# A change to a kernel

A Trainium2 kernel in raw Bass. Each change is traced through the code before it is run; then its result is given, and at the end why.

## The inputs

From the reference program:

~~~python
D_MODEL = 1024
BATCH = 1
SEQ = 1024
DEPTH = 2
DEC_BATCH = 8
DEC_SEQ = 1
PAST_LEN = 1024
PAGE_SIZE = 128
N_MIXERS = 2
N_CONV_LAYERS = (DEPTH + 1) // 2
N_ATTN_LAYERS = DEPTH // 2
CONV_WIDTH = 31
N_HEADS = 16
N_KV_HEADS = 4
HEAD_DIM = D_MODEL // N_HEADS
GROUP = N_HEADS // N_KV_HEADS
ROT_DIM = HEAD_DIM // 4
ROPE_THETA = 500000.0
WINDOW = 128
BLOCK = 128
D_FF = 11 * D_MODEL // 4
FFN_CONV_WIDTH = 3
EPS = 1e-6
kernel_name = "hybrid_conformer_conv_swa_sink_convffn_step"
_drawn_inputs = setup_inputs
def setup_inputs(seed: int = 0) -> dict:
    key = jax.random.key(seed)
    ks = jax.random.split(key, 26)
    def nrm(k, shape, scale=1.0):
        return jax.random.normal(k, shape, jnp.float32) * scale
    buf = min(WINDOW, PAST_LEN)
    qkv_w = (N_HEADS + 2 * N_KV_HEADS) * HEAD_DIM
    return {
        "x_prompt": nrm(ks[0], (BATCH, SEQ, D_MODEL)),
        "x_sample": nrm(ks[1], (DEC_BATCH, DEC_SEQ, D_MODEL)),
        "state_conv": nrm(ks[2], (N_CONV_LAYERS, DEC_BATCH, CONV_WIDTH - 1, D_MODEL), 0.5),
        "cache_k": nrm(ks[3], (N_ATTN_LAYERS, DEC_BATCH, buf, N_KV_HEADS, HEAD_DIM)),
        "cache_v": nrm(ks[4], (N_ATTN_LAYERS, DEC_BATCH, buf, N_KV_HEADS, HEAD_DIM)),
        "state_ffn": nrm(ks[5], (DEPTH, DEC_BATCH, FFN_CONV_WIDTH - 1, D_FF)),
        "norm_mix": 1.0 + nrm(ks[6], (DEPTH, D_MODEL), 0.01),
        "norm_ffn": 1.0 + nrm(ks[7], (DEPTH, D_MODEL), 0.01),
        "norm_final": 1.0 + nrm(ks[8], (D_MODEL,), 0.01),
        "conv_w_pw1": nrm(ks[9], (N_CONV_LAYERS, D_MODEL, 2 * D_MODEL), D_MODEL ** -0.5),
        "conv_b_pw1": nrm(ks[10], (N_CONV_LAYERS, 2 * D_MODEL), 0.01),
        "conv_w_dw": nrm(ks[11], (N_CONV_LAYERS, CONV_WIDTH, D_MODEL), CONV_WIDTH ** -0.5),
        "conv_b_dw": nrm(ks[12], (N_CONV_LAYERS, D_MODEL), 0.01),
        "conv_ln_g": 1.0 + nrm(ks[13], (N_CONV_LAYERS, D_MODEL), 0.01),
        "conv_ln_b": nrm(ks[14], (N_CONV_LAYERS, D_MODEL), 0.01),
        "conv_w_pw2": nrm(ks[15], (N_CONV_LAYERS, D_MODEL, D_MODEL), D_MODEL ** -0.5),
        "conv_b_pw2": nrm(ks[16], (N_CONV_LAYERS, D_MODEL), 0.01),
        "attn_w_qkv": nrm(ks[17], (N_ATTN_LAYERS, D_MODEL, qkv_w), D_MODEL ** -0.5),
        "attn_sinks": nrm(ks[18], (N_ATTN_LAYERS, N_HEADS), 0.5),
        "attn_w_o": nrm(ks[19], (N_ATTN_LAYERS, N_HEADS * HEAD_DIM, D_MODEL), (N_HEADS * HEAD_DIM) ** -0.5),
        "ffn_w_in": nrm(ks[20], (DEPTH, D_MODEL, 2 * D_FF), D_MODEL ** -0.5),
        "ffn_w_dw": nrm(ks[21], (DEPTH, FFN_CONV_WIDTH, D_FF), FFN_CONV_WIDTH ** -0.5),
        "ffn_b_dw": nrm(ks[22], (DEPTH, D_FF), 0.01),
        "ffn_w_down": nrm(ks[23], (DEPTH, D_FF, D_MODEL), D_FF ** -0.5),
    }
def setup_inputs(seed=0):
    import zlib
    import numpy as np
    out = dict(_drawn_inputs(seed))
    spreads = {}
    factors = {'norm_mix': 4.711,
     'norm_ffn': 5.08,
     'norm_final': 34.863,
     'conv_b_pw1': 5.357,
     'conv_b_dw': 4.128,
     'conv_ln_g': 7.02,
     'conv_ln_b': 8.0,
     'conv_b_pw2': 4.699,
     'attn_sinks': 64.0,
     'ffn_b_dw': 8.0}
    for name, (base, spread) in spreads.items():
        noise = np.random.default_rng([zlib.crc32(name.encode()), seed]).standard_normal(out[name].shape)
        drawn = base * np.exp(spread * noise) if base else spread * noise
        out[name] = __import__('jax').numpy.asarray(drawn.astype(out[name].dtype))
    for name, factor in factors.items():
        out[name] = (out[name] * factor).astype(out[name].dtype)
    return out
~~~

## The kernel

This version passes the check below. Parts that the changes do not touch are left out, as marked.

~~~python
from contextlib import ExitStack, contextmanager
import numpy as np
import concourse.bass as bass
from concourse import mybir
F32 = mybir.dt.float32
F32R = mybir.dt.float32r
ALU = mybir.AluOpType
ACT = mybir.ActivationFunctionType
AX = mybir.AxisListType.X
P = 128
D = 1024
KT = D // P
# ... lines 13 to 17 left out
BANK = 512
NB = SEQ // P
F = 2816
FT = F // P
# ... lines 22 to 32 left out
HT = T // 2
QC = HT // 2
KP = KT // 2
ND = 2
NU = 7
FA = FT - ND
UA = NU * FA
MGROUPS = [(4 * g, min(4 * g + 4, FT)) for g in range((FT + 3) // 4)]
UB = KT * len(MGROUPS)
UL = UA + UB
MM_BEFORE = [28, 100]
# ... lines 44 to 108 left out
def build(nc, a):
    ctx = ExitStack()
    with ctx:
# ... lines 112 to 122 left out
        MD = nc.dram_tensor("mid_spill", (FT, P, T), F32, kind="Internal").ap()
        with ExitStack() as s:
            WF = sb("WF", [P, 2, 2, D], F32, s)
        W = sb("W", [P, 2, 2, D], F32R)
        RAW = sb("RAW", [P, 2, D])
        CST = sb("CST", [P, NCONST])
        PAR = sb("PAR", [P, NPAR, KT])
        FPAR = sb("FPAR", [P, 2 * NFR, FT])
# ... lines 131 to 147 left out
        GKEEP = sb("GKEEP", [P, 2, FT, 2 + NS])
# ... lines 149 to 203 left out
        S2W, RAWX = WK[:, 2, HT:HT + BANK], WK[:, 3, 0:BANK]
# ... lines 205 to 215 left out
        def z_slot(f):
            return 0 if (f - ND) % 2 == 0 else 3
        V_SLOT, Y_SLOT = 1, 2
        def unit(part, n, t=W):
            return t[:, n % 4 // 2, part, n % 2 * BANK:(n % 2 + 1) * BANK]
        def quad(l, f, i):
            if i < 3:
                return i, 32 * (l * (FA + UB // 4) + f - ND + 1)
            if (f - ND) % 2 == 0:
                return 3, 32 * (l * (FA // 2 + UB // 4) + (f - ND) // 2 + 1)
            return 4, 32 * (l * (FA // 2) + (f - ND) // 2 + 1)
        def down_quad(l, u):
            q = (0, 2, 1, 3)[u % 4]
            before = FA if q < 3 else FA // 2
            return q, 32 * ((l + 1) * before + l * (UB // 4) + u // 4 + 1)
        def raw_quad(q):
            return RAWX if q == 4 else RAW[:, q // 2, q % 2 * BANK:(q % 2 + 1) * BANK]
# ... lines 233 to 273 left out
        s_mm = sem("dense_done")
# ... lines 275 to 322 left out
        s_q = [sem(f"raw_quarter_loaded{q}") for q in range(5)]
        s_us = sem("weight_sum_ready")
        s_uh = sem("weight_unit_hi")
        s_ul = sem("weight_unit_ready")
        s_ud = sem("product_done")
# ... lines 328 to 393 left out
        HEADS, KV_READY, KV_ROWS = 2 + 2 * KT, 5, 2
        ROW_DMAS, HIST_DMAS, TAP_DMAS = 8, 2, 5
        XBANKS = (1, 4, 2, 5, 6, 7, 1, 4, 2, 5, 6, 7, 2, 5, 6, 7)
        GAINS, TAPS = R_DW * KT, (NPAR - R_DW) * KT
        FROWS = ACC2[:, 0:7 * P].rearrange("p (t n) -> p t n", t=7)
        ROWS = WK[:, 0, 0:4 * P].rearrange("p (t n) -> p t n", t=4)
        XUNITS = [(half, m) for half in range(2) for m in range(KT)]
        def X_PS(u):
            return PS[:, XBANKS[u], :]
        def x_half(t, u):
            half, m = XUNITS[u]
            return t[:, m, half * BANK:(half + 1) * BANK]
        STORES = 13
        s_late_dmas = [0]
        block = ctx.enter_context(nc.Block())
        @block.sync
        def _(sp):
            ready = Count()
            n = [0]
            def load(src_halves, slot):
                if n[0] >= 2:
                    sp.wait_ge(s_w, ready.at(1))
                n[0] += 1
                for h, src in enumerate(src_halves):
                    dst = RAW[h * HD:(h + 1) * HD, slot, :]
                    dst = dst.rearrange("p (k n) -> p k n", k=src.shape[-2])
                    sp.dma_start(dst, src).then_inc(s_raw[slot], 16)
                ready.n += 1
            def halves(w, col):
                return [w[h * HD:(h + 1) * HD, :, bass.ds(col, P)] for h in range(2)]
            w_quads = [a["ffn_w_in"][l].rearrange("(j o p) n -> o p j n", o=2, p=P) for l in range(2)]
            def quarter(signal, q, src):
                for h in range(2):
                    dst = raw_quad(q)[h * HD:(h + 1) * HD, 0:src.shape[1] * P].rearrange("p (k n) -> p k n", k=src.shape[1])
                    sp.dma_start(dst, src[h * HD:(h + 1) * HD]).then_inc(signal, 16)
            def in_quarter(l, f, i):
                q, _ = quad(l, f, i)
                col = f * P + (F if i >= 2 else 0)
                quarter(s_q[q], q, w_quads[l][i % 2, :, :, col:col + P])
            def down_quarter(l, u):
                lo, hi = MGROUPS[u // KT]
# ... lines 435 to 442 stand in the diff
                    sp.wait_ge(s_ul, l * UL + UA + u - 3)
                m = u % KT
                quarter(s_q[q], q, w_dn[l][:, lo:hi, m * P:(m + 1) * P])
            def store_mid(l, f):
                sp.wait_ge(s_m, l * FT + f + 1)
                sp.dma_start(MD[f], MM).then_inc(s_md, 16)
            def load_mid(l, g):
                if g == 0:
                    sp.wait_ge(s_ud, l * UA + UA - NU + 3)
                elif g < 3:
                    sp.wait_ge(s_ud, (l + 1) * UA)
                else:
                    sp.wait_ge(s_mm, MM_BEFORE[l] + KT * (g - 2 if g < 5 else g - 1))
                lo, hi = MGROUPS[g]
                sp.wait_ge(s_md, 16 * (l * FT + hi))
                for t in range(hi - lo):
                    done = l * len([1 for b, e in MGROUPS if e - b > t]) + g
                    if done:
                        sp.wait_ge(s_ml[t], 16 * done)
                    sp.dma_start(MFR[mid_group(g)][:, t, 1, :], MD[lo + t]).then_inc(s_ml[t], 16)
            def gate_rows_out(l):
                sp.wait_ge(s_gkt, 3 * (l + 1))
                sp.dma_start(a["new_ffn_prompt"][l, 0], GROWS[0:2, 0:F]).then_inc(s_gks, 16)
                sp.dma_start(a["new_ffn_sample"][l, :, 1, :], GROWS[2:2 + NS, 0:F]).then_inc(s_gks, 16)
            MM = WK[:, 6, 0:T]
            def ffn(l):
                for f in range(ND):
                    load(halves(w_in[l], f * P), 0)
                    load(halves(w_in[l], f * P + F), 1)
                sp.wait_ge(s_w, ready.at(1))
                in_quarter(l, ND, 0)
                in_quarter(l, ND, 1)
                store_mid(l, 0)
                sp.wait_ge(s_w, ready.at())
                in_quarter(l, ND, 2)
                in_quarter(l, ND, 3)
                sp.wait_ge(s_sum, 2 if l == 0 else 4)
                in_quarter(l, ND + 1, 3)
                store_mid(l, 1)
# ... lines 482 to 490 stand in the diff
                        in_quarter(l, f + 2, 3)
                    store_mid(l, f)
                for u in range(4):
                    down_quarter(l, u)
                load_mid(l, 0)
                store_mid(l, FT - 1)
                for g in range(len(MGROUPS)):
                    if g + 1 < len(MGROUPS):
                        load_mid(l, g + 1)
                    if g == 2:
                        gate_rows_out(l)
                        if l == 0:
                            sp.dma_start(WK[:, 7:9, 0:T], a["const_rope"].rearrange("p (a n) -> p a n", a=2)).then_inc(s_tab, 16)
                    for m in range(KT):
                        u = g * KT + m + 4
                        if u < UB:
                            down_quarter(l, u)
                sp.wait_ge(s_ul, (l + 1) * UL)
            def relay_in(i):
                sp.wait_ge(s_gs, i + 1)
                for g in range(NGR):
                    if i > 0:
                        sp.wait_ge(s_td, NGR * (i - 1) + g + 1)
                    for r in range(NPH):
                        dst = PB[r * PCH:(r + 1) * PCH, :, g, PAD:PAD + SPP].bitcast(F32)
                        src = GS[g * PCH:(g + 1) * PCH, :, (NPH - 1 - r) * SPP:(NPH - r) * SPP].bitcast(F32)
                        sp.dma_start(dst, src).then_inc(s_in[g], 16)
            def last_rows_out():
                for g in range(NGR):
                    sp.wait_ge(s_ev, NGR * (KT - 1) + g + 1)
                    for r in range(NPH // 2):
                        sp.dma_start(conv_rows(KT - 1, g, r), CP[r * PCH:(r + 1) * PCH, g, :]).then_inc(s_out, 16)
            def prompt(half, first, last):
                for b in range(first, last):
                    sp.dma_start(XIN[:, b, :], a["x_prompt"][0, b * P:(b + 1) * P, :]).then_inc(s_x[half], 16)
            def stacked(base, src, signal):
                done, count = 0, src.shape[0]
                while done < count:
                    row = base + done
                    n = min(count - done, P - row % P)
                    sp.dma_start(FROWS[row % P:row % P + n, row // P, :], src[done:done + n]).then_inc(signal, 16)
                    done += n
# ... lines 533 to 548 left out
            for l in range(2):
                b = l * NFR
                stacked((b + FR_W) * FT, a["ffn_w_dw"][l].rearrange("k (f p) -> (k f) p", p=P), s_late)
                stacked((b + FR_B) * FT, a["ffn_b_dw"][l:l + 1].rearrange("k (f p) -> (k f) p", p=P), s_late)
                stacked((b + FR_ST) * FT, a["state_ffn"][l].rearrange("b k (f p) -> (b k f) p", p=P), s_late)
# ... lines 554 to 613 left out
                    sp.wait_ge(s_ya, n_ // 2 + 1)
                sp.dma_start(a["y_prompt"][0, n_ * P:(n_ + 1) * P, :], YOUT[:, n_, :]).then_inc(s_st, 16)
            sp.wait_ge(s_trr, yr.next())
            sp.dma_start(a["y_sample"][:, 0, :], WK[0:NS, 7, 0:D]).then_inc(s_st, 16)
            sp.wait_ge(s_cks, 16 * 2)
            sp.wait_ge(s_gks, 16 * 4)
            sp.wait_ge(s_st, 16 * STORES)
        @block.gpsimd
        def _(pool):
            started, ready, hi = Count(), Count(), Count()
            raw = [Count(), Count()]
            def split(slot, per, free):
                pool.wait_ge(s_raw[slot], raw[slot].next(per))
                if free:
                    pool.wait_ge(s_wstart, started.at())
                started.n += 1
                halve(slot)
            def halve(slot):
                pool.sem_inc(s_go, 1)
                nc.gpsimd.tensor_copy(W[:, slot, 0, :], RAW[:, slot, :]).then_inc(s_hi, hi.up())
                pool.wait_ge(s_hi, hi.at())
                nc.gpsimd.tensor_tensor(W[:, slot, 1, :], RAW[:, slot, :],
                                                  W[:, slot, 0, :].bitcast(F32), ALU.subtract).then_inc(s_w, ready.up())
            def stretch(count, per=32):
                with turns(pool, 0, count // 2, {started: 2, ready: 2, hi: 2, raw[0]: per, raw[1]: per}):
                    split(0, per, True)
                    split(1, per, True)
            def ffn_units(l):
                split(0, 32, True)
                split(1, 32, True)
                split(0, 32, True)
                split(1, 32, True)
                for f in range(ND, FT):
                    if f == ND:
                        units_head(l, f)
                    units_tail(l, f)
                    if f + 1 < FT:
                        units_head(l, f + 1)
                for u in range(UB):
                    down_unit(l, u)
            def minus_hi(l, f, i, src):
# ... lines 655 to 690 stand in the diff
                q, landed = down_quad(l, u)
                pool.wait_ge(s_q[q], landed)
                if u < 4:
                    pool.wait_ge(s_ud, (l + 1) * UA + u - 3)
                else:
                    pool.wait_ge(s_mm, MM_BEFORE[l] + u - 3)
                nc.gpsimd.tensor_copy(unit(0, u)[:, 0:n], raw_quad(q)[:, 0:n]).then_inc(s_uh, 1)
                pool.wait_ge(s_uh, l * UL + UA + u + 1)
                nc.gpsimd.tensor_tensor(unit(1, u)[:, 0:n], raw_quad(q)[:, 0:n], unit(0, u)[:, 0:n].bitcast(F32),
                                        ALU.subtract).then_inc(s_ul, 1)
            def after_units(l):
                pool.wait_ge(s_mm, MM_BEFORE[l] + UB - 2)
                split(0, 32, True)
                pool.wait_ge(s_mm, MM_BEFORE[l] + UB)
                split(1, 32, True)
            nc.gpsimd.memset(COEF[:, :, :], 0.0).then_inc(s_cz, 1)
            split(0, 32, False)
            split(1, 32, True)
            def add_conv(i):
                pool.wait_ge(s_d, i + 1)
                if i == 0:
                    nc.gpsimd.tensor_copy(ACC, CONV[:, 0, :]).then_inc(s_cs, 1)
                    pool.wait_ge(s_sqc, 1)
                    nc.gpsimd.tensor_copy(ACC2[:, :], SQC).then_inc(s_cs, 1)
                    return
                pool.wait_ge(s_cs, 2 * i)
                nc.gpsimd.tensor_tensor(ACC, ACC, CONV[:, i, :], ALU.add).then_inc(s_cs, 1)
                pool.wait_ge(s_sqc, i + 1)
                nc.gpsimd.tensor_tensor(ACC2[:, :], ACC2[:, :], SQC, ALU.add).then_inc(s_cs, 1)
            split(0, 32, True)
            split(1, 32, True)
            for i in range(2, KT):
                split(0, 32, True)
                split(1, 32, True)
                if i == 3:
                    add_conv(0)
                if i >= 3:
                    add_conv(i - 2)
            split(0, 32, True)
            pool.wait_ge(s_raw[1], raw[1].next(32))
            pool.wait_ge(s_td, NGR * (KT - 2) + 1)
# ... lines 732 to 747 left out
        def attention_dve(dve, finish_last_tile, heads_lo):
# ... lines 749 to 756 left out
            def keys_lo(p):
                dve.wait_ge(s_kvh, kvh.next(2 if p == 0 else 1))
                v.tensor_tensor(KR[:, 1, p, P:PADK], WK[:, K_TILE[p], 0:T], KR[:, 0, p, P:PADK].bitcast(F32),
                                        ALU.subtract).then_inc(s_kv, own.up())
# ... lines 761 to 764 left out
            def values_lo():
                v.memset(VR[:, :, 0, :].bitcast(F32), 0.0).then_inc(s_kv, own.up())
                dve.wait_ge(s_kvh, kvh.next(2))
                v.tensor_tensor(VR[:, 1, 1:NB + 1, :].rearrange("p (a b) n -> p a (b n)", b=2), PS[:, 4:8, :],
                                        VR[:, 0, 1:NB + 1, :].rearrange("p (a b) n -> p a (b n)", b=2).bitcast(F32),
                                        ALU.subtract).then_inc(s_kv, own.up())
# ... lines 771 to 774 left out
            def q_lo(n, p):
                dve.wait_ge(s_qh, qh.next())
                v.tensor_tensor(QS[:, p, 1, :].rearrange("p (g n) -> p g n", g=GROUP),
                                       QA[:, p, :, n * P:(n + 1) * P],
                                       QS[:, p, 0, :].rearrange("p (g n) -> p g n", g=GROUP).bitcast(F32), ALU.subtract).then_inc(s_qs, qs.up())
            def stats(n, p, b):
# ... lines 781 to 788 left out
                v.tensor_tensor(by_half(SMALL[:, b, 2, :]), by_half(SMALL[:, b, 1, :]), nsink, ALU.subtract).then_inc(s_nm, nm.up())
            def norm(n, p, b):
                dve.wait_ge(s_ex, ex.next())
                v.tensor_tensor(SMALL[:, b, 5, :], SMALL[:, b, 3, :], SMALL[:, b, 4, :], ALU.add).then_inc(s_small, small.up())
                dve.wait_ge(s_small, small.at())
                v.reciprocal(SMALL[:, b, 6, :], SMALL[:, b, 5, :]).then_inc(s_pd, pn.up())
            def probs_lo():
                dve.wait_ge(s_pth, pth.next())
                v.tensor_tensor(PT[:, 1], PS[:, 4:6, :], PT[:, 0].bitcast(F32), ALU.subtract).then_inc(s_ptl, ptl.up())
# ... lines 798 to 853 left out
            v.tensor_tensor(sn, sn, neg, ALU.add).then_inc(s_small, small.up())
            dve.wait_ge(s_small, small.at())
            v.tensor_tensor(sw, sw, wide(neg), ALU.add).then_inc(s_svx, svx.up())
            dve.wait_ge(s_sa, sa.next())
            v.tensor_reduce(den, sbw, mybir.AxisListType.XY, ALU.add).then_inc(s_small, small.up())
            dve.wait_ge(s_small, small.at())
            v.tensor_tensor(den, den, es, ALU.add).then_inc(s_small, small.up())
            dve.wait_ge(s_small, small.at())
            v.tensor_tensor(den, den, sn, ALU.add).then_inc(s_small, small.up())
# ... lines 863 to 890 left out
        def _(dve):
# ... lines 892 to 896 left out
            sums, root, rec, bc, bcr = (Count() for _ in range(5))
# ... lines 898 to 900 left out
            def split_lo(m, x, gain=None):
                dve.wait_ge(s_hh, hh.next())
                if gain is None:
                    v.tensor_tensor(htile(1, m), x, htile(0, m).bitcast(F32), ALU.subtract).then_inc(s_h, h.up())
                else:
                    v.scalar_tensor_tensor(htile(1, m), x, gain, htile(0, m).bitcast(F32),
                                                 ALU.mult, ALU.subtract).then_inc(s_h, h.up())
            def add_square(o):
                dve.wait_ge(s_sq, sq.next())
                dve.wait_ge(s_acc, acc.at())
                v.tensor_tensor(ACC, ACC, SQ[o], ALU.add).then_inc(s_acc, acc.up())
            def clear_acc():
                if sums.due():
                    dve.wait_ge(s_sum, sums.at())
# ... lines 915 to 918 left out
            def norm_scale():
                sums.n += 1
# ... lines 921 to 928 left out
            def x_add(m, s, bias=None):
                dve.wait_ge(s_mm, mm.next())
                x = chunks(tile(X, m))
                if bias is None:
                    v.tensor_tensor(x, side(s), x, ALU.add).then_inc(s_pr, pr.up())
                else:
                    v.scalar_tensor_tensor(x, side(s), bias, x, ALU.add, ALU.add).then_inc(s_pr, pr.up())
# ... lines 936 to 969 left out
            def first_samples():
# ... lines 971 to 975 left out
                v.tensor_tensor(H[:, 1, :, SEQ:T], xs, H[:, 0, :, SEQ:T].bitcast(F32), ALU.subtract).then_inc(s_xs, 1)
            for u, (half, m) in enumerate(XUNITS):
                dve.wait_ge(s_hh, hh.next())
                lo = v.scalar_tensor_tensor(x_half(H[:, 1], u), X_PS(u), par(m, R_MIX), x_half(H[:, 0], u).bitcast(F32),
                                            ALU.mult, ALU.subtract)
# ... lines 981 to 987 left out
            def first_square(m):
                dve.wait_ge(s_sq, m + 1)
                if acc.due():
                    dve.wait_ge(s_acc, acc.at())
                    v.tensor_tensor(ACC, ACC, SQ[m % 2], ALU.add).then_inc(s_acc, acc.up())
                else:
                    v.tensor_tensor(ACC, SQ[0], SQ[1], ALU.add).then_inc(s_acc, acc.up())
# ... lines 995 to 1015 left out
            def conv_samples(i):
# ... lines 1017 to 1023 left out
                v.tensor_reduce(TM[:, 240:248], TM[:, 0:240].rearrange("p (b k) -> p b k", b=NS), AX, ALU.add).then_inc(s_v, own.up())
                dve.wait_ge(s_v, own.at())
                v.scalar_tensor_tensor(TM[:, 248:256], GL[:, SEQ:T], par(i, R_DW + HIST), TM[:, 240:248],
                                            ALU.mult, ALU.add).then_inc(s_v, own.up())
                dve.wait_ge(s_v, own.at())
                v.tensor_scalar(by_phase(CONV[:, i, :])[:, :, SPP:TPP], phases(TM[:, 248:256]), par(i, R_BDW), None,
                                ALU.add).then_inc(s_smp, 1)
            def shift_tile(i):
                dve.wait_ge(s_out, 16 * NGR * NPH * (i + 1))
                dve.wait_ge(s_smp, i + 1)
                v.tensor_tensor(CONV[:, i, :], CONV[:, i, :], M0, ALU.subtract).then_inc(s_d, 1)
# ... lines 1035 to 1040 left out
            def ffn_parameters():
# ... lines 1042 to 1044 left out
                v.tensor_copy(flat[:, 4 * P:2 * NFR * FT], PS[:, 7, 0:2 * NFR * FT - 4 * P]).then_inc(s_trr, trr.up())
            def glu_lo(i):
# ... lines 1047 to 1050 left out
                v.tensor_tensor(GS[:, 1, 0:SEQ].rearrange("p (r n) -> p r n", r=NPH), phases(GL[:, 0:SEQ]),
                                GS[:, 0, 0:SEQ].rearrange("p (r n) -> p r n", r=NPH).bitcast(F32), ALU.subtract).then_inc(s_gs, 1)
            def lag_tables():
# ... lines 1054 to 1058 left out
                v.tensor_tensor(COEFL[:, :, :].rearrange("p a b -> p (a b)"), table, rounded.bitcast(F32),
                                ALU.subtract).then_inc(s_v, own.up())
# ... lines 1061 to 1068 left out
            for i in range(KT):
                dve.wait_ge(s_mm, mm.next())
# ... lines 1071 to 1080 left out
                else:
# ... lines 1082 to 1084 left out
                    dve.wait_ge(s_mm, mm.next())
# ... lines 1086 to 1090 left out
                v.scalar_tensor_tensor(GL, TA, par(i, R_B1), SIG, ALU.add, ALU.mult).then_inc(s_glu, 1)
# ... lines 1092 to 1126 left out
            v.scalar_tensor_tensor(TOK[:, 0, 0:NB], PS[:, 4, 0:NB], 1.0 / D, TOK[:, 0, 0:NB], ALU.mult, ALU.subtract)
            v.scalar_tensor_tensor(TOK[0:NS, 0, NB:NB + 1], PS[0:NS, 4, NB:NB + 1], 1.0 / D, TOK[0:NS, 0, NB:NB + 1],
                                   ALU.mult, ALU.subtract).then_inc(s_var, 1)
            dve.wait_ge(s_mu, 1)
            def centred(m):
                v.tensor_tensor(CONV[:, m, :], CONV[:, m, :], MU, ALU.subtract).then_inc(s_cg, 1)
# ... lines 1133 to 1143 left out
            for m in range(KT):
# ... lines 1145 to 1149 left out
                v.tensor_tensor(H[:, 1, m, :], LNOUT[m % 3], H[:, 0, m, :].bitcast(F32), ALU.subtract).then_inc(s_h, h.up())
# ... lines 1151 to 1157 left out
            def ffn(l):
                base = l * NFR
                def gate(s, f):
                    dve.wait_ge(s_mm, mm.next())
# ... lines 1162 to 1166 left out
                    v.scalar_tensor_tensor(t, GB[:, 1:1 + SEQ], fpar(f, base + FR_W + 1), t, ALU.mult, ALU.add).then_inc(s_v, own.up())
                    dve.wait_ge(s_v, own.at())
                    v.scalar_tensor_tensor(t, GB[:, 0:SEQ], fpar(f, base + FR_W), t, ALU.mult, ALU.add).then_inc(s_v, own.up())
                    sample_taps(f)
                def sample_taps(f):
# ... lines 1172 to 1174 left out
                    v.scalar_tensor_tensor(t, st[:, 1, :], fpar(f, base + FR_W + 1), t, ALU.mult, ALU.add).then_inc(s_v, own.up())
                    dve.wait_ge(s_v, own.at())
                    v.scalar_tensor_tensor(t, st[:, 0, :], fpar(f, base + FR_W), t, ALU.mult, ALU.add).then_inc(s_gc, gc.up())
                def value(s):
                    dve.wait_ge(s_silu, silu.next())
                    dve.wait_ge(s_mm, mm.next())
# ... lines 1181 to 1186 left out
                def operand_sums(j):
                    e, o = 2 * j, 2 * j + 1
                    first, second = slice(0, HT), slice(HT, T)
                    ge, go = par(e, R_FFN + l), par(o, R_FFN + l)
                    v.tensor_tensor(T1F[:, j, :], X[:, e, second], X[:, e, first], ALU.subtract).then_inc(s_ts, ts.up())
                    dve.wait_ge(s_ta, ta.next())
                    v.scalar_tensor_tensor(T3F[:, j, :], X[:, o, second], go, T2F[:, j, :], ALU.mult, ALU.subtract).then_inc(s_ts, ts.up())
                    dve.wait_ge(s_ts, ts.at())
                    v.scalar_tensor_tensor(T2F[:, j, :], X[:, e, first], ge, T3F[:, j, :], ALU.mult, ALU.add).then_inc(s_ts, ts.up())
                    dve.wait_ge(s_th, th.next())
                    v.scalar_tensor_tensor(T1L[:, j, :], T1F[:, j, :], ge, T1H[:, j, :].bitcast(F32), ALU.mult, ALU.subtract).then_inc(s_tl, 1)
                    dve.wait_ge(s_th, th.next())
                    v.tensor_tensor(T3L[:, j, :], T3F[:, j, :], T3H[:, j, :].bitcast(F32), ALU.subtract).then_inc(s_tl, 1)
                    dve.wait_ge(s_th, th.next())
                    v.tensor_tensor(T2L[:, j, :], T2F[:, j, :], T2H[:, j, :].bitcast(F32), ALU.subtract).then_inc(s_tl, 1)
                def last_operand_sum(j):
                    e, o = 2 * j, 2 * j + 1
                    if j == 0:
                        dve.wait_ge(s_mm, MM_BEFORE[l])
                    out = HF[:, 1, e, HT:T]
                    dve.wait_ge(s_tl, 16 * l + 3 * j + 3)
                    v.tensor_tensor(out, T2H[:, j, :].bitcast(F32), T2L[:, j, :].bitcast(F32), ALU.add).then_inc(s_v, own.up())
                    dve.wait_ge(s_v, own.at())
                    v.scalar_tensor_tensor(out, X[:, o, 0:HT], par(o, R_FFN + l), out, ALU.mult, ALU.subtract).then_inc(s_ts, ts.up())
                def last_operand_lo(j):
                    e = 2 * j
                    dve.wait_ge(s_th, th.next())
                    v.tensor_tensor(H[:, 1, e, HT:T], HF[:, 1, e, HT:T], H[:, 0, e, HT:T].bitcast(F32), ALU.subtract).then_inc(s_tl, 1)
                def taps(f, lo, hi):
                    t = TT[:, lo:hi]
                    dve.wait_ge(s_t2, t2.next())
                    v.scalar_tensor_tensor(t, GB[:, 1 + lo:1 + hi], fpar(f, base + FR_W + 1), t, ALU.mult, ALU.add).then_inc(s_v, own.up())
                    dve.wait_ge(s_v, own.at())
                    return v.scalar_tensor_tensor(t, GB[:, lo:hi], fpar(f, base + FR_W), t, ALU.mult, ALU.add)
                def first_half(f):
                    n, done = l * FA + f - ND, l * UA + NU * (f - ND)
                    y = product(Y_SLOT)
                    dve.wait_ge(s_ud, done + 4)
                    dve.wait_ge(s_p1, n + 1)
                    v.tensor_tensor(y, y, pair_of(S1P), ALU.add).then_inc(s_v, own.up())
                    dve.wait_ge(s_t2, t2.at())
                    dve.wait_ge(s_v, own.at())
# ... lines 1229 to 1239 stand in the diff
                    v.tensor_tensor(vv, vv, pair_of(U2P), ALU.add).then_inc(s_v, own.up())
                    dve.wait_ge(s_v, own.at())
                    v.tensor_tensor(pair_of(GB[:, 2 + HT:2 + T]), vv, pair_of(RS[:, HT:T]), ALU.mult).then_inc(s_gf, 1)
                    dve.wait_ge(s_gf, 2 * n + 2)
                    taps(f, HT, SEQ).then_inc(s_v, own.up())
                    sample_taps(f)
                def values(f):
                    n, done = l * FA + f - ND, l * UA + NU * (f - ND)
                    z, y = product(z_slot(f)), product(Y_SLOT)
                    dve.wait_ge(s_silu, silu.next())
                    dve.wait_ge(s_ud, done + 7)
                    v.tensor_tensor(z, z, pair_of(TT[:, 0:HT]), ALU.mult).then_inc(s_v, own.up())
                    dve.wait_ge(s_v, own.at())
                    dve.wait_ge(s_md, 16 * m_.at())
                    v.tensor_tensor(pair_of(MM[:, 0:HT]), z, pair_of(RS[:, 0:HT]), ALU.mult).then_inc(s_zr, 1)
                    dve.wait_ge(s_silu, silu.next())
                    dve.wait_ge(s_c22, n + 1)
# ... lines 1257 to 1262 stand in the diff
                    v.tensor_tensor(MGR[b][:, t, 1, :], MFR[b][:, t, 1, :], MGR[b][:, t, 0, :].bitcast(F32), ALU.subtract).then_inc(s_mid, 1)
                sums.n += 1
                operand_sums(0)
                token_scale()
                operand_sums(1)
                token_broadcast()
                if l == 0:
                    dve.wait_ge(s_cks, 16 * 2)
                v.memset(GB[:, 0:2], 0.0).then_inc(s_v, own.up())
                dve.wait_ge(s_v, own.at())
                gate(0, 0)
                operand_sums(2)
# ... lines 1275 to 1287 stand in the diff
                        mid_lo(0, 1)
                    values(f)
                mid_lo(0, 2)
                mid_lo(0, 3)
                for g in range(len(MGROUPS) - 1):
                    lo, hi = MGROUPS[g + 1]
                    for m in range(KT):
                        x_add(m, m % 2)
                        if m % 2 == 1 and m // 2 < hi - lo:
                            mid_lo(g + 1, m // 2)
                residual(lambda o: o, None, True, R_MIX + 1 if l == 0 else None)
            ffn(0)
            heads, swapped = Count(), Count()
            v.memset(SW, 0.0).then_inc(s_sz, 1)
            norm_scale()
            dve.wait_ge(s_gks, 16 * 2)
            for j in range(2):
                dve.wait_ge(s_mm, mm.next())
                v.tensor_tensor(chunks(WK[:, 4 + j, 0:T]), side(j), chunks(RS), ALU.mult).then_inc(s_pr, pr.up())
            dve.wait_ge(s_tab, 16)
            v.tensor_tensor(COS, COS, RS, ALU.mult).then_inc(s_v, own.up())
            dve.wait_ge(s_v, own.at())
            v.tensor_tensor(SIN, SIN, RS, ALU.mult).then_inc(s_v, own.up())
            dve.wait_ge(s_v, own.at())
            def raw_heads(t):
                s = t % 2
                dve.wait_ge(s_mm, mm.next())
                if heads.due():
                    dve.wait_ge(s_heads, heads.at())
                v.tensor_copy(chunks(WK[:, 1 + t % 2, 0:T]), side(s)).then_inc(s_pr, pr.up())
            def turn_heads(t):
                if heads.due():
                    dve.wait_ge(s_heads, heads.at())
                dve.wait_ge(s_pr, pr.at())
                v.tensor_tensor(WK[:, 3, 0:T], WK[:, 1 + t % 2, 0:T], COS, ALU.mult).then_inc(s_v, own.up())
            def turned_heads(t):
                R = WK[:, 1 + t % 2, 0:T]
                T1 = WK[:, 3, 0:T]
                dve.wait_ge(s_swap, swapped.next(16 * 4))
                dve.wait_ge(s_v, own.at())
                v.tensor_tensor(R, SW, SIN, ALU.mult).then_inc(s_v, own.up())
                dve.wait_ge(s_v, own.at())
                if t < 2:
                    v.tensor_tensor(WK[:, K_TILE[t], 0:T], T1, R, ALU.add).then_inc(s_heads, heads.up())
# ... lines 1332 to 1335 left out
                for o in range(2):
                    src = slice(o * HD, (o + 1) * HD)
                    v.tensor_tensor(QA[rows, j // 2, 2 * (q % 2) + o, :], T1[src, :], R[src, :], ALU.add).then_inc(s_heads, heads.up())
# ... lines 1339 to 1344 left out
            def heads_lo(m, cols):
                dve.wait_ge(s_hh, hh.next())
                v.tensor_tensor(H[:, 1, m, cols], qt[:, m, cols], H[:, 0, m, cols].bitcast(F32), ALU.subtract).then_inc(s_h, h.up())
# ... lines 1348 to 1360 left out
        def _(act):
# ... lines 1362 to 1373 left out
            hh, h, sums, root = Count(), Count(), Count(), Count()
# ... lines 1375 to 1379 left out
            def roots():
                act.wait_ge(s_sum, sums.next())
# ... lines 1382 to 1384 left out
            def residual(row, gain=None, freed=None):
# ... lines 1386 to 1403 left out
                if freed is not None:
                    act.wait_ge(s_hf, freed)
                    first_sides(0, FIRST)
                    act.wait_ge(s_mm, pr.n + 1)
# ... lines 1408 to 1447 left out
            for s, half in ((0, WK[:, 3, 0:T]), (1, WK[:, 2, 0:T])):
                act.wait_ge(s_mm, s + 1)
# ... lines 1450 to 1527 left out
            def ffn(l):
# ... lines 1529 to 1548 left out
                def unit_hi(f, i):
                    n = NU * (f - ND) + i
                    if i in (0, 3, 6):
                        q, landed = quad(l, f, {0: 0, 3: 1, 6: 3}[i])
                        act.wait_ge(s_q[q], landed)
                        src = raw_quad(q)
                        if n < 2:
                            act.wait_ge(s_mm, MM_BEFORE[l] - 1)
                        elif n < 4:
                            act.wait_ge(s_mm, MM_BEFORE[l])
                        else:
                            act.wait_ge(s_ud, l * UA + n - 3)
                    else:
                        act.wait_ge(s_us, 4 * (l * FA + f - ND) + {1: 1, 2: 2, 4: 3, 5: 4}[i])
                        src = S2W if i == 2 else unit(1, n, WF)
                        if i == 2:
                            if n < 4:
                                act.wait_ge(s_mm, MM_BEFORE[l])
                            else:
                                act.wait_ge(s_ud, l * UA + n - 3)
                    F_(unit(0, n), src, ACT.Copy).then_inc(s_uh, 1)
                def gate_half(f, lo, hi):
                    act.wait_ge(s_gf, 2 * l * FA + gt.next())
# ... lines 1572 to 1578 left out
                def copied(f, i, dst, slot, signal):
                    act.wait_ge(s_ud, l * UA + NU * (f - ND) + i + 1)
# ... lines 1581 to 1596 left out
                unit_hi(ND, 0)
                unit_hi(ND, 1)
                for j in range(KP):
                    last_operand_hi(j)
                unit_hi(ND, 2)
                for f in range(ND, FT):
# ... lines 1603 to 1609 left out
                    if f + 1 < FT:
# ... lines 1611 to 1613 left out
                    if f + 1 < FT:
# ... lines 1615 to 1636 left out
            def take_gate_rows(l, part):
                act.wait_ge(s_gk, 3 * l + part + 1)
                if part == 0:
                    act.wait_ge(s_md, 16 * FT * (l + 1))
# ... lines 1641 to 1663 left out
            act.wait_ge(s_mm, pr.n + 4 + KT)
# ... lines 1665 to 1720 left out
            act.wait_ge(s_rec, sums.n + 1)
# ... lines 1722 to 1838 left out
        def _(pe):
# ... lines 1840 to 1844 left out
            sums, rec, bc, bcr = (Count() for _ in range(4))
# ... lines 1846 to 1852 left out
            def dense(side, slot, wait_h=False, hooks={}, free=False):
# ... lines 1854 to 1869 left out
                last.then_inc(s_mm, mm.up())
            def dense_pair():
# ... lines 1872 to 1874 left out
                for k in range(KT):
                    pe.wait_ge(s_h, h.next())
                    for slot in range(2):
# ... lines 1878 to 1884 left out
                        if k == KT - 1:
                            last.then_inc(s_mm, mm.up())
            def products(l, f):
                n, first = l * FA + f - ND, f == ND
                u0, done0 = l * UL + NU * (f - ND), l * UA + NU * (f - ND)
                z = z_slot(f)
                def run(i, slot, operand, opened, closed):
                    pe.wait_ge(s_ul, u0 + i + 1)
                    w0 = NU * (f - ND) + i
                    for j in range(KP):
                        if first and i in FRESH:
                            pe.wait_ge(s_tl, 16 * l + FRESH[i](j))
                        for q, (wp, hp) in enumerate(PASSES):
                            for c in range(2):
                                last = matmul(PS[:, 2 * slot + c, 0:QC], unit(wp, w0)[:, j * P:(j + 1) * P],
# ... lines 1900 to 1902 left out
                    last.then_inc(s_ud, 1)
# ... lines 1904 to 1906 left out
                elif f == ND + 1:
# ... lines 1908 to 1918 left out
                if not first:
                    pe.wait_ge(s_m, l * FT + f)
# ... lines 1921 to 1927 left out
            def down(l, g, m):
                lo, hi = MGROUPS[g]
                u, side, b = g * KT + m, m % 2, mid_group(g)
                pe.wait_ge(s_ul, l * UL + UA + u + 1)
                if u == 0:
                    assert mm.n == MM_BEFORE[l]
                    pe.wait_ge(s_gf, 2 * (l + 1) * FA)
                    pe.wait_ge(s_zr, (l + 1) * FA - 1)
                if u == 1:
                    pe.wait_ge(s_m, (l + 1) * FT)
                begin_group()
                for t in range(hi - lo):
                    if m == 0:
                        pe.wait_ge(s_mid, l * FT + lo + t + 1)
                    for q, (wp, hp) in enumerate(PASSES):
                        for c in range(NCH):
                            last = matmul(PS[:, 3 * side + c, 0:CH], unit(wp, u)[:, t * P:(t + 1) * P],
                                          MGR[b][:, t, hp, c * CH:(c + 1) * CH],
                                          start=(t == 0 and q == 0), stop=(t == hi - lo - 1 and q == 2))
                last.then_inc(s_mm, mm.up())
            def token_sums():
# ... lines 1949 to 1953 left out
                last.then_inc(s_sum, sums.up())
# ... lines 1955 to 1972 left out
            def turn_unit(u):
# ... lines 1974 to 1976 left out
                before = [o for o in range(u) if XBANKS[o] == XBANKS[u]]
                if before:
                    old = before[-1]
# ... lines 1980 to 2013 left out
            def ffn_rows():
                pe.wait_ge(s_late, 16 * s_late_dmas[0])
                pe.wait_ge(s_coef, 2)
                for t in range(7):
                    n = min(P, 2 * NFR * FT - t * P)
# ... lines 2019 to 2060 left out
            last.then_inc(s_mm, mm.up())
# ... lines 2062 to 2066 left out
            last.then_inc(s_mm, mm.up())
# ... lines 2068 to 2138 left out
            def gate_rows(l, part):
                if part > 0:
                    pe.wait_ge(s_gkt, 3 * l + part)
                for j, f in enumerate(range(8 * part, min(8 * part + 8, FT))):
                    last = transpose(PS[0:2 + NS, 6 + j // 4, (j % 4) * P:(j % 4 + 1) * P], GKEEP[:, l, f, :])
                last.then_inc(s_gk, 1)
            def ffn(l):
# ... lines 2146 to 2149 left out
                for f in range(ND, FT):
# ... lines 2151 to 2182 left out
            for slot in range(2):
# ... lines 2184 to 2187 left out
                last.then_inc(s_mm, mm.up())
# ... lines 2189 to 2195 left out
            for b in range(NB):
                if b == 3:
                    pe.wait_ge(s_root, sums.n + 1)
# ... lines 2199 to 2231 left out
~~~

## The check

Each version is built for the chip and then run in the instruction-level simulator with its race detector on. The run must end, and the outputs must be finite and agree with the reference within bounds. A version can fail by a data race, a semaphore race, a deadlock, NaN or inf, wrong values, a read of memory that it has not written, or a refusal by the build. The simulator fills memory that was never written with NaN and refuses most reads of bytes that still belong to an earlier tile.

## Change 1, to the kernel above

~~~diff
--- before.py
+++ after.py
@@ -435,8 +435,10 @@
                 q, _ = down_quad(l, u)
                 if u == 0 or u == 1:
                     sp.wait_ge(s_us, 4 * FA * (l + 1) - 1)
+                    sp.wait_ge(s_ul, l * UL + UA - NU + 1)
                 elif u == 2:
                     sp.wait_ge(s_us, 4 * FA * (l + 1))
+                    sp.wait_ge(s_ul, l * UL + UA - NU + 4)
                 elif u == 3:
                     sp.wait_ge(s_ul, l * UL + UA - NU)
                 else:
@@ -482,9 +484,11 @@
                 for f in range(ND, FT - 1):
                     n = l * FA + f - ND
                     sp.wait_ge(s_us, 4 * n + 3)
+                    sp.wait_ge(s_ul, l * UL + NU * (f - ND) + 1)
                     in_quarter(l, f + 1, 0)
                     in_quarter(l, f + 1, 2)
                     sp.wait_ge(s_us, 4 * n + 4)
+                    sp.wait_ge(s_ul, l * UL + NU * (f - ND) + 4)
                     in_quarter(l, f + 1, 1)
                     if f + 2 < FT:
                         sp.wait_ge(s_ul, l * UL + NU * (f - ND + 1))
@@ -655,36 +659,18 @@
                 n = NU * (f - ND) + i
                 pool.wait_ge(s_uh, l * UL + n + 1)
                 nc.gpsimd.tensor_tensor(unit(1, n), src, unit(0, n).bitcast(F32), ALU.subtract).then_inc(s_ul, 1)
-            def raw_of(l, f, i):
-                q, landed = quad(l, f, i)
-                pool.wait_ge(s_q[q], landed)
-                return raw_quad(q)
             def units_head(l, f):
-                n, sums = NU * (f - ND), 4 * (l * FA + f - ND)
-                a11, a21, a22 = raw_of(l, f, 0), raw_of(l, f, 2), raw_of(l, f, 3)
-                minus_hi(l, f, 0, a11)
-                if f == ND:
-                    pool.wait_ge(s_mm, MM_BEFORE[l] - 1)
-                else:
-                    pool.wait_ge(s_ud, l * UA + n + 1 - 3)
-                nc.gpsimd.tensor_tensor(unit(1, n + 1, WF), a21, a22, ALU.add).then_inc(s_us, 1)
-                pool.wait_ge(s_us, sums + 1)
-                pool.wait_ge(s_ul, l * UL + n)
-                nc.gpsimd.tensor_tensor(S2W, unit(1, n + 1, WF), a11, ALU.subtract).then_inc(s_us, 1)
+                n = NU * (f - ND)
+                minus_hi(l, f, 0, raw_quad(quad(l, f, 0)[0]))
+                pool.wait_ge(s_us, 4 * (l * FA + f - ND) + 2)
                 minus_hi(l, f, 1, unit(1, n + 1, WF))
-                pool.wait_ge(s_us, sums + 2)
                 minus_hi(l, f, 2, S2W)
             def units_tail(l, f):
-                n, sums = NU * (f - ND), 4 * (l * FA + f - ND)
-                a11, a12, a21, a22 = (raw_of(l, f, i) for i in range(4))
-                minus_hi(l, f, 3, a12)
-                pool.wait_ge(s_ud, l * UA + n + 4 - 3)
-                nc.gpsimd.tensor_tensor(unit(1, n + 4, WF), a11, a21, ALU.subtract).then_inc(s_us, 1)
+                n = NU * (f - ND)
+                minus_hi(l, f, 3, raw_quad(quad(l, f, 1)[0]))
                 minus_hi(l, f, 4, unit(1, n + 4, WF))
-                pool.wait_ge(s_ud, l * UA + n + 5 - 3)
-                nc.gpsimd.tensor_tensor(unit(1, n + 5, WF), a12, S2W, ALU.subtract).then_inc(s_us, 1)
                 minus_hi(l, f, 5, unit(1, n + 5, WF))
-                minus_hi(l, f, 6, a22)
+                minus_hi(l, f, 6, raw_quad(quad(l, f, 3)[0]))
             def down_unit(l, u):
                 lo, hi = MGROUPS[u // KT]
                 n = (hi - lo) * P
@@ -1229,11 +1215,13 @@
                     v.tensor_tensor(pair_of(GB[:, 2:2 + HT]), y, pair_of(RS[:, 0:HT]), ALU.mult).then_inc(s_gf, 1)
                     dve.wait_ge(s_gf, 2 * n + 1)
                     taps(f, 0, HT).then_inc(s_gc, gc.up())
-                def second_half(f):
+                def upper_half(f):
                     n, done = l * FA + f - ND, l * UA + NU * (f - ND)
                     dve.wait_ge(s_ud, done + 5)
                     dve.wait_ge(s_p5, n + 1)
                     v.tensor_tensor(product(Y_SLOT), product(z_slot(f)), pair_of(S5P), ALU.add).then_inc(s_c22, 1)
+                def second_half(f):
+                    n, done = l * FA + f - ND, l * UA + NU * (f - ND)
                     dve.wait_ge(s_ud, done + 6)
                     dve.wait_ge(s_p6, n + 1)
                     vv = product(V_SLOT)
@@ -1257,6 +1245,30 @@
                     v.tensor_tensor(y, y, pair_of(TT[:, HT:T]), ALU.mult).then_inc(s_v, own.up())
                     dve.wait_ge(s_v, own.at())
                     v.tensor_tensor(pair_of(MM[:, HT:T]), y, pair_of(RS[:, HT:T]), ALU.mult).then_inc(s_m, m_.up())
+                def raw_of(f, i):
+                    q, landed = quad(l, f, i)
+                    dve.wait_ge(s_q[q], landed)
+                    return raw_quad(q)
+                def first_weight_sums(f):
+                    n, before = NU * (f - ND), 4 * (l * FA + f - ND)
+                    a11, a21, a22 = raw_of(f, 0), raw_of(f, 2), raw_of(f, 3)
+                    if f == ND:
+                        dve.wait_ge(s_mm, MM_BEFORE[l] - 1)
+                    else:
+                        dve.wait_ge(s_ud, l * UA + n + 1 - 3)
+                    v.tensor_tensor(unit(1, n + 1, WF), a21, a22, ALU.add).then_inc(s_us, 1)
+                    dve.wait_ge(s_us, before + 1)
+                    if f > ND:
+                        dve.wait_ge(s_ul, l * UL + n - NU + 3)
+                    v.tensor_tensor(S2W, unit(1, n + 1, WF), a11, ALU.subtract).then_inc(s_us, 1)
+                def last_weight_sums(f):
+                    n, before = NU * (f - ND), 4 * (l * FA + f - ND)
+                    a11, a12, a21 = (raw_of(f, i) for i in range(3))
+                    dve.wait_ge(s_ud, l * UA + n + 4 - 3)
+                    v.tensor_tensor(unit(1, n + 4, WF), a11, a21, ALU.subtract).then_inc(s_us, 1)
+                    dve.wait_ge(s_ud, l * UA + n + 5 - 3)
+                    dve.wait_ge(s_us, before + 2)
+                    v.tensor_tensor(unit(1, n + 5, WF), a12, S2W, ALU.subtract).then_inc(s_us, 1)
                 def mid_lo(g, t):
                     dve.wait_ge(s_mh, mh.next())
                     b = mid_group(g)
@@ -1275,13 +1287,18 @@
                 value(1)
                 operand_sums(3)
                 gate(0, 1)
+                first_weight_sums(ND)
                 value(1)
                 for j in range(KP):
                     last_operand_sum(j)
                 for j in range(KP):
                     last_operand_lo(j)
                 for f in range(ND, FT):
+                    last_weight_sums(f)
                     first_half(f)
+                    upper_half(f)
+                    if f + 1 < FT:
+                        first_weight_sums(f + 1)
                     second_half(f)
                     if f == FT - 1:
                         mid_lo(0, 0)
~~~

### Trace

1. The diff, hunk by hunk.
   - `down_quarter`: sync gains `s_ul >= l*UL+UA-NU+1` for u = 0, 1 and `s_ul >= l*UL+UA-NU+4` for u = 2.
   - sync `ffn`: it gains `s_ul >= l*UL+NU*(f-ND)+1` before quarters 0 and 2 of f+1, and `+4` before quarter 1.
   - Pool: `raw_of` and the four weight-sum instructions leave `units_head` and `units_tail`. Their `s_q`, `s_mm`, `s_ud`, `s_us` and `s_ul` waits go with them, and a wait `s_us >= sums+2` stays.
   - Vector: `second_half` splits into `upper_half` and `second_half`.
   - Vector: `raw_of`, `first_weight_sums` and `last_weight_sums` arrive, writing WF units, S2W and `s_us`.
   - Vector `ffn` order: `first_weight_sums(ND)` between `gate(0, 1)` and `value(1)`; then per f: last sums, `first_half`, `upper_half`, first sums of f+1, `second_half`, `values`.

2. Constants: FT = 22, ND = 2, FA = 20, NU = 7, UA = 140, UB = 8*6 = 48, UL = 188. MGROUPS has six groups, the last of two tiles. Per f the product order in `s_ud` is i = 0..6, and `s_us` takes four increments per f.

3. `s_us` order. Increments 1 and 2 come from the first sums, 3 and 4 from the last sums, all on Vector. Is the order still 1,2,3,4 for each f? Program order is first(ND), last(ND), first(ND+1), last(ND+1). Inc 2 follows `s_us >= before+1`. Inc 3 is issued after inc 2 with only an `s_ud` wait between; inc 4 waits for `before+2`, not +3. All four are on one engine whose queue the Trainium skill calls strict FIFO. The old Pool code likewise had inc 3 and 4 adjacent. Consumers: ScalarE `4*n + {1:1, 2:2, 4:3, 5:4}` keeps its meaning.

4. Raw quarter reuse. Formerly Pool both summed and split, so `s_us` on Pool implied earlier Pool work. Quarter 0 (a11) readers now: ScalarE `unit_hi` i=0, Pool `minus_hi` i=0, Vector sums 1b and 3. Sync waits `s_us >= 4n+3` (Vector done with a11, a21) and `s_ul >= NU*k+1` (Pool's minus_hi 0 done, which itself waited on `s_uh`, so ScalarE is done). Quarter 2 (a21) readers: sums 1 and 3 only. Closed.
   - Quarter 1 (a12) readers: ScalarE i=3, Pool i=3, sum 4. Waits `4n+4` and `NU*k+4`. Closed.
   - Quarter 3/4 (a22) readers: sum 1 on Vector, ScalarE i=6, Pool i=6. The f+2 load waits `s_ul >= NU*(k+1)`, so Pool's minus_hi 6 is done; it follows Pool units 1 and 2, which need `s_us >= sums+2`. Sum 1 is therefore covered transitively.
   - Down quarters: u=0 lands in q 0 and u=1 in q 2, with `UA-NU+1` naming the last f's unit 0. u=2 uses q 1, with `+4`. u=3 uses q 3: `UA-NU` is 19 f's done; f=20 used q 3 ((20-2)%2 = 0) and f=21 used q 4 (RAWX). Closed.

5. `s_q` waits removed from Pool. `minus_hi` 0 reads raw a11 after `s_uh`, and ScalarE waited `s_q` for i = 0, 3, 6 with `{0: 0, 3: 1, 6: 3}`. So landed data reaches Pool transitively. `minus_hi` 1 and 2 read WF and S2W after `s_us`. `minus_hi` 4 and 5 read WF after `s_uh`, for which ScalarE waited 4n+3 and 4n+4. Closed.

6. Slot reuse. WF unit n+1 shares slot (n+1)%4 with the WF/W unit n-3. WF appears in its own `with ExitStack() as s`, so W probably aliases its bytes; `unit(1, n, WF)` is then the lo half of slot n%4. Writer of unit n+1 waits `s_ud >= l*UA+n+1-3` = n-2 products done, i.e. product index n-3 finished, the old occupant. Sum 3: unit n+4, wait n+1, product n done. Sum 4: n+2. These equal the removed waits. The first f: `s_mm >= MM_BEFORE-1`, as removed.
   - `unit(1, n-3)`'s final writer was Pool, consumed by product n-3, so order is transitive. Closed.

7. S2W: written by sum 2, read by ScalarE i=2, Pool `minus_hi` 2 and sum 4. The rewrite for f+1 waits `s_ul >= l*UL + n-NU+3`: the prior f's minus_hi 2 done (counts 0,1,2 → +3), ScalarE before it through `s_uh`. Sum 4 of the prior f is on Vector; the sum 2 rewrite waits `s_us >= before+1`, which counts sum 4 done. Closed. For f == ND no `s_ul` wait: S2W is `WK[:, 2, HT:HT+BANK]`, which may hold scratch earlier. Formerly Pool waited `s_ul >= l*UL+n`, of no help for WK. ScalarE i=2 waits `MM_BEFORE`, n<4. RAWX at slot 3 is gated by `s_sum`. Who touches WK slot 2 at that moment?

8. First-f question. Previously the sums were written after `s_mm >= MM_BEFORE-1`. Now the same wait stands on Vector at a position after `gate(0, 1)`. Does it deadlock? Vector's `gate` consumes `s_mm` in order. Per dense tile pair ND=2 gives four dense products: gate 0, value 0, gate 1, value 1, with slots 0/1. MM_BEFORE is the count on reaching the last, so MM_BEFORE-1 is the third dense, gate(0,1)'s own. `gate(0, 1)` has consumed it already. No dependence on later Vector work, except raw quarters: a22 needs sync's `s_w >= ready.at()` for all ND loads, which need Pool's splits. Pool's `split(1,32,True)` last waits `s_wstart`, set as the tensor engine begins using slots; `s_w` fourth pair only needs earlier dense to free W. The last dense (value 1) may wait for its PSUM side, freed by Vector's `value(0)` which precedes. So no cycle. Between a22's load and sum 1, sync executes `store_mid(l, 0)`, waiting `s_m >= l*FT+1`, the first `value(1)`, issued earlier on Vector. It sits before quarters 2 and 3, so the new position after that `value(1)` is fine. Closed.
   - After sum 1, `in_quarter(l, ND+1, 3)` and `store_mid(l,1)` follow, needing the second `value(1)`, later on Vector. Sum 1 does not need them.

9. WK slot 2 under S2W at the early spot. The old Pool code could write S2W at the same `s_mm` and `s_q` state, concurrent with Vector; the write now stands at one place in Vector's program order. `operand_sums(3)` precedes. Vector's `value(1)` and `last_operand_sum` come after; they were unordered against the Pool write before too, except through `s_us`.

10. Steady-state deadlock. `last_weight_sums(f)` waits `s_ud >= n+2`, products 0 and 1 of f. Those need units 0 and 1, from `s_us` 1 (issued) and Pool. Do products 0..1 of f need Vector work still ahead? `products` for non-first waits `s_m >= l*FT+f`, i.e. `values(f-1)`, before in Vector order. For first, `FRESH` waits `s_tl`, all operand sums earlier. a12 for f+1: sync waits `s_us >= 4n+4`, `s_ul >= +4` of f; Pool unit 3 precedes. But a11 of f+1 needs sync past `store_mid(l, f-1)`, needing `values(f-1)`, earlier. Fine.
    - `first_weight_sums(f+1)` waits, before `second_half(f)`, for a11, a21, a22 of f+1. a22 of f+1 was loaded in iteration f-1 after `s_ul >= NU*(f-ND)`, before `store_mid(f-1)`. a11 and a21 after `s_us >= 4n+3`. All reachable. `s_ud >= NU*(k+1)-2` = product 4 of f done; `upper_half` already waited done+5. `s_ul >= n-NU+3` reachable. Product 4 in slots freed by Vector? `upper_half` moved ahead of the sums, freeing `s_c22`. Closed.
    - Sync's quarter-1 wait sits before `in_quarter(f+2, 3)`; `s_ul` unit 6 of f uses landed a22. ScalarE: unit_hi(f+1,0..2) positions are partly unprinted; if ScalarE puts unit_hi(f+1, 1) before `gate_half` for the upper half, Vector's sum precedes `second_half`, matching this order.
    - Pool: units_tail(f) then units_head(f+1), no direct Vector back-dependence beyond `s_us`.

11. Legality. Operands are SBUF fp32, at 512-column units; two SBUF inputs all start at partition 0. WF is F32, written without rounding as before. `l` is in Vector's `ffn(l)` scope. `product`, `own` unaffected; no Count changes since sums use explicit values. `mh`, `mid_lo` order unchanged. For l=1 `s_ul >= 188 + ...` with all layer-0 units done.

12. Forecast: a pass. Riskiest access is the S2W rewrite by Vector while Pool and ScalarE may still read it, closed by `dve.wait_ge(s_ul, l * UL + n - NU + 3)`. Remaining risk is unprinted ScalarE and tensor-engine order.

Verdict before the run: it passes the check (chance of passing: 77 in 100).

### Result

The version passed the check. It also gave the right result on a Trainium2 chip.

## Why change 1 passed

A near version failed with a data race:

~~~text
RaceCondition: Single-core race (core 0)
WRITE(RAW) without proper synchronization with prior op READ(RAW) which is Pool instruction #80, but this WRITE is only synchronized with Pool instructions through #78. The current op is SDMA packets on HWDGE queue of SP (qSPDynamicHW) engines 0,1,2,3,4,5,6,7,8,9,10,11,12,13,14,15 (#239 on engine 0).
Prior Instruction I-1657 :  PL TensorTensor wait:S[weight_unit_hi]>=4 out=[dt.float32r@W_set+3584:[[4096, 128], [1, 512]]] in=[dt.float32@RAW_set+512:[[2048, 128], [1, 512]], dt.float32@W_set+2560:[[4096, 128], [1, 512]]] op=AluOpType.subtract  update:S[weight_unit_ready]++1
[cut]
~~~

From that version to this one:

~~~diff
--- before.py
+++ after.py
@@ -436,6 +436,8 @@
                 if u == 0 or u == 1:
                     sp.wait_ge(s_us, 4 * FA * (l + 1) - 1)
+                    sp.wait_ge(s_ul, l * UL + UA - NU + 1)
                 elif u == 2:
                     sp.wait_ge(s_us, 4 * FA * (l + 1))
+                    sp.wait_ge(s_ul, l * UL + UA - NU + 4)
                 elif u == 3:
                     sp.wait_ge(s_ul, l * UL + UA - NU)
@@ -483,7 +485,9 @@
                     n = l * FA + f - ND
                     sp.wait_ge(s_us, 4 * n + 3)
+                    sp.wait_ge(s_ul, l * UL + NU * (f - ND) + 1)
                     in_quarter(l, f + 1, 0)
                     in_quarter(l, f + 1, 2)
                     sp.wait_ge(s_us, 4 * n + 4)
+                    sp.wait_ge(s_ul, l * UL + NU * (f - ND) + 4)
                     in_quarter(l, f + 1, 1)
                     if f + 2 < FT:
~~~

It most easily breaks where the sync queue reloads a raw quarter that Pool still reads. Before the change Pool issued every weight sum, so the fourth `s_us` increment of a tile stood behind `minus_hi(l, f, 3, a12)` in Pool's own stream. After it the sums are on Vector, and `s_us` no longer says anything about that Pool read.

The near version lacked the four `s_ul` waits. Its message names a Pool subtract that waits `weight_unit_hi >= 4` and reads `RAW_set+512`. That is l = 0, f = ND, i = 3: n + 1 = 4, and `raw_quad(1)` starts at column 512. The write is an SP DMA, likely `in_quarter(l, f + 1, 1)`; the message does not print its destination.

`sp.wait_ge(s_us, 4 * n + 4)` there counts only Vector sums. The added `sp.wait_ge(s_ul, l * UL + NU * (f - ND) + 4)` asks for 4, the increment of that very subtract. The `+ 1` line does the same for quarter 0, and `UA - NU + 1` and `UA - NU + 4` for the last tile's quarters before the down loads. The near version lacked those three waits too, but its message reports no fault at them. The two `+ 1` waits look implied already: sum 3 waits `s_ud` for the tile's first product, which itself waits `s_ul` for its unit. The rule, from the message and the code: the overwriting DMA must wait, directly or through a chain of waits, until the last reader on a compute engine is done.

The trace in hindsight. The forecast was right. Step 4 decided it, with the right readers and counts for each quarter.

Step 3 is false in "only an `s_ud` wait between": `raw_of` waits stand there too, and `second_half` and `values` for later tiles. "Likewise had inc 3 and 4 adjacent" is false: the old code had `minus_hi` for i = 4 between them.

Step 8 is false in "Between a22's load and sum 1, sync executes `store_mid(l, 0)`": that store precedes `in_quarter(l, ND, 2)` and `in_quarter(l, ND, 3)`. Its "`value(0)`" is printed as `value(1)`. Its last point is wrong for `in_quarter(l, ND + 1, 3)`, which waits for `s_sum`; only `store_mid(l, 1)` needs the second `value(1)`.

Step 6's aliasing ("probably"), step 8's tensor-engine order, step 9's slot 2 question and step 10's ScalarE order rested on left-out lines. The pass settles that no race or deadlock showed there.

To carry over. When work moves from one engine to another, list each buffer whose reuse was guarded by that work's semaphore, and check that the overwriting DMA still waits for the readers left on the old engine.
